# A change to a kernel

A Trainium2 kernel in Tile. Each change is traced through the code before it is run; then its result is given, and at the end why.

## The inputs

From the reference program:

~~~python
D_MODEL = 1024
BATCH = 1
SEQ = 256
DEPTH = 2
GRID_W = 64
CTX_LEN = 256
BLOCK = 128
WINDOW = 128
ROPE_THETA = 10000.0
EPS = 1e-6
NEG = -1e30
A_HEADS = 8
A_KV = 2
A_HD = 128
B_HEADS = 8
B_KV = 2
B_HD = 128
C_HEADS = 4
C_DK = 256
C_DV = 512
D_FF = 4 * D_MODEL
N_MOD = 6
A_Q = A_HEADS * A_HD
A_KVW = A_KV * A_HD
B_Q = B_HEADS * B_HD
B_KVW = B_KV * B_HD
C_QK = C_HEADS * C_DK
C_V = C_HEADS * C_DV
IN_SIZES = (A_Q, A_KVW, A_KVW, B_Q, B_KVW, B_KVW, C_QK, C_QK, C_V, C_V, D_MODEL, D_MODEL, D_MODEL)
IN_WIDTH = sum(IN_SIZES)
kernel_name = "hybrid_parallel_gqa_window_retention_dit"
_drawn_inputs = setup_inputs
def setup_inputs(seed: int = 0) -> dict:
    key = jax.random.key(seed)
    ks = jax.random.split(key, 24)
    f32 = jnp.float32
    nrm = lambda k, shape, fan: jax.random.normal(k, shape, f32) * (fan ** -0.5)
    gain = lambda k, shape: 1.0 + 0.05 * jax.random.normal(k, shape, f32)
    gamma0 = 1.0 - 2.0 ** (-5.0 - jnp.arange(C_HEADS, dtype=f32))
    base_logit = jnp.log(gamma0) - jnp.log1p(-gamma0)
    return {
        "x": jax.random.normal(ks[0], (BATCH, SEQ, D_MODEL), f32),
        "c": jax.random.normal(ks[1], (BATCH, D_MODEL), f32),
        "ctx": jax.random.normal(ks[2], (BATCH, CTX_LEN, D_MODEL), f32),
        "c_ctx": jax.random.normal(ks[3], (D_MODEL,), f32),
        "w_ada": 0.5 * nrm(ks[4], (DEPTH, D_MODEL, N_MOD * D_MODEL), D_MODEL),
        "b_ada": 0.02 * jax.random.normal(ks[5], (DEPTH, N_MOD * D_MODEL), f32),
        "norm1_g": gain(ks[6], (DEPTH, D_MODEL)),
        "norm2_g": gain(ks[7], (DEPTH, D_MODEL)),
        "w_in": nrm(ks[8], (DEPTH, D_MODEL, IN_WIDTH), D_MODEL),
        "qn_g": gain(ks[9], (DEPTH, A_HD)),
        "kn_g": gain(ks[10], (DEPTH, A_HD)),
        "sink": jax.random.normal(ks[11], (DEPTH, B_HEADS), f32),
        "ret_logit": base_logit + 0.1 * jax.random.normal(ks[12], (DEPTH, 2, C_HEADS), f32),
        "ret_norm_g": gain(ks[13], (DEPTH, C_V)),
        "w_pa": nrm(ks[14], (DEPTH, A_Q, D_MODEL), A_Q),
        "w_pb": nrm(ks[15], (DEPTH, B_Q, D_MODEL), B_Q),
        "w_pc": nrm(ks[16], (DEPTH, C_V, D_MODEL), C_V),
        "w_o": nrm(ks[17], (DEPTH, D_MODEL, D_MODEL), D_MODEL),
        "w_ff1": nrm(ks[18], (DEPTH, D_MODEL, D_FF), D_MODEL),
        "w_ff2": nrm(ks[19], (DEPTH, D_FF, D_MODEL), D_FF),
        "final_g": gain(ks[20], (D_MODEL,)),
    }
def setup_inputs(seed=0):
    import zlib
    import numpy as np
    out = dict(_drawn_inputs(seed))
    spreads = {}
    factors = {'norm1_g': 3.631,
     'qn_g': 8.0,
     'kn_g': 8.0,
     'sink': 64.0,
     'ret_norm_g': 7.444,
     'norm2_g': 3.882}
    for name, (base, spread) in spreads.items():
        noise = np.random.default_rng([zlib.crc32(name.encode()), seed]).standard_normal(out[name].shape)
        drawn = base * np.exp(spread * noise) if base else spread * noise
        out[name] = __import__('jax').numpy.asarray(drawn.astype(out[name].dtype))
    for name, factor in factors.items():
        out[name] = (out[name] * factor).astype(out[name].dtype)
    return out
~~~

## The kernel

This version passes the check below. Parts that the changes do not touch are left out, as marked.

~~~python
import numpy as np
import concourse.bass as bass
import concourse.tile as tile
from concourse import mybir
F32 = mybir.dt.float32
F32R = mybir.dt.float32r
I32 = mybir.dt.int32
AF = mybir.ActivationFunctionType
ALU = mybir.AluOpType
AX = mybir.AxisListType
P = 128
D = 1024
KT = D // P
LAT = 256
CTX = 256
TOK = LAT + CTX
DEPTH = 2
GRID_W = 64
EPS = 1e-6
NEG = -1e30
HD = 128
C_HEADS = 4
FF = 4 * D
A_Q, A_K, A_V = 0, 1024, 1280
B_Q, B_K, B_V = 1536, 2560, 2816
C_Q, C_K, C_V, C_G = 3072, 4096, 5120, 7168
G_A, G_B, G_C = 9216, 10240, 11264
N_UNITS = DEPTH * 200 + 16 + 32 + 48 + 6
RAW_BUFS = 6
AHEAD = 3
S_AHEAD = 3
NE = 4
G_STAT = 1
G_SPREAD = 3
G_MID = 2
G_AHEAD = 2
A0 = 5
EARLY = 2
STAT = 0
SPREAD = 1
WARM2 = 3
SPOT = 1
LATE = 5
S_BADA = 0
S_N1 = S_BADA + DEPTH * 48
S_N2 = S_N1 + DEPTH * 8
S_FG = S_N2 + DEPTH * 8
S_QN = S_FG + 8
S_KN = S_QN + DEPTH
S_C = S_KN + DEPTH
S_RN = S_C + 16
S_SINK = S_RN + DEPTH * 16
S_LOGIT = S_SINK + DEPTH * 8
S_N = S_LOGIT + DEPTH * 8
T_ID = 0
T_SEL = 128
T_COSA = T_SEL + 2
T_SINA, T_COSC, T_SINC = T_COSA + 256, T_COSA + 512, T_COSA + 768
T_D = T_COSA + 1024
T_N = T_D + 384
class Pair:
    def __init__(self, h, l):
        self.h, self.l = h, l
    def cols(self, a, b):
        return Pair(self.h[:, a:b], self.l[:, a:b])
class Unit:
    def __init__(self, kind, mat, layer, ks, col):
        self.desc = (kind, mat, layer, tuple(ks), col)
        self.raw = self.pair = None
        self.eng = None
        self.n = 768 if kind == "K" else 1024
class Item:
    def __init__(self, units, run, split=True, need=None):
        self.units, self.run, self.split, self.need = units, run, split, need
class Builder:
    def __init__(self, tc, stream, xT, cvec, small, tabs, out, pools):
        self.tc, self.nc = tc, tc.nc
        self.T, self.S, self.V = tc.nc.tensor, tc.nc.scalar, tc.nc.vector
        self.stream, self.xT, self.cvec, self.small_d, self.tabs_d, self.out = stream, xT, cvec, small, tabs, out
        self.pool, self.stp, self.ps, self.const = pools
        self.units = []
        self.items = []
        self.side = []
        self.now = 0
        self.forced = 0
        self.limit = 2
    def s2(self, dt=F32, shape=(128, 512), name="s2"):
        return self.pool.tile(list(shape), dt, tag="s2", name=name)
    def p4(self, shape=(128, 2, 512), name="p4"):
        return self.pool.tile(list(shape), F32R, tag="p4", name=name)
    def st(self, n, name="st"):
        return self.stp.tile([128, 8], F32, tag="st", name=name)[:, 0:n]
    def bank(self, tag, name=None):
        return self.ps.tile([128, 512], F32, tag=tag, name=name or tag)
    def pair(self, n, wide=False):
        if n == TOK or wide:
            t = self.p4(name="pair")
        else:
            t = self.s2(F32R, (128, 2, 256), name="pairs")
        return Pair(t[:, 0, 0:n], t[:, 1, 0:n])
    def split(self, pair, src, eng=None):
        self.S.activation(out=pair.h, in_=src, func=AF.Copy)
        (eng or self.V).tensor_tensor(out=pair.l, in0=src, in1=pair.h.bitcast(F32), op=ALU.subtract)
    def mm3(self, out, w, x, first, last):
        mm = self.T.matmul
        mm(out, lhsT=w.h, rhs=x.h, start=first, stop=False)
        mm(out, lhsT=w.h, rhs=x.l, start=False, stop=False)
        mm(out, lhsT=w.l, rhs=x.h, start=False, stop=last)
    def rsqrt(self, src, n, mult):
        V = self.V
# ... lines 111 to 122 left out
    def col_stats(self, sq, n, bank="S"):
        ps = self.bank(bank, "stat")
        for t in range(n // 128):
            self.T.matmul(ps[:, t:t + 1], lhsT=sq[:, t * 128:(t + 1) * 128], rhs=self.ones[:, 0:1], start=True, stop=True)
        return ps[:, 0:n // 128]
    def spread(self, r, n, bank="S"):
        dg = self.s2(name="diag")
        R = self.bank(bank, "R")
        for t in range(n // 128):
            c = slice(t * 128, (t + 1) * 128)
            self.V.tensor_scalar(out=dg[:, c], in0=self.ident, scalar1=r[:, t:t + 1], scalar2=None, op0=ALU.mult)
            self.T.matmul(R[:, c], lhsT=self.ones, rhs=dg[:, c], start=True, stop=True)
        return R
    def load_to(self, n):
        n = min(n, len(self.units))
        while self.loaded < n:
            u = self.units[self.loaded]
            u.raw = self.pool.tile([128, 1024], F32, tag="raw", name="raw")
            self.nc.sync.dma_start(out=u.raw[:, 0:u.n], in_=self.stream[self.loaded][:, 0:u.n])
            self.loaded += 1
    def split_to(self, n):
        n = min(n, len(self.units))
        while self.done < n:
            u = self.units[self.done]
            self.load_to(self.done + 1)
            if u.split:
                H, L = self.p4((128, 1024), "wh"), self.p4((128, 1024), "wl")
                u.pair = Pair(H, L)
                self.split(u.pair.cols(0, u.n), u.raw[:, 0:u.n], u.eng)
            self.done += 1
            self.load_to(self.done + RAW_BUFS)
    def push(self, fn, delay=None, cond=None):
        self.side.append((self.now + (self.delay if delay is None else delay), cond, fn))
    def side_step(self, force=False):
        for i, (t, cond, fn) in enumerate(self.side):
            if (force or t <= self.now) and (cond is None or cond()):
                del self.side[i]
                fn()
                return True
        return False
class Layers(Builder):
    def setup(self):
        nc, V, S, T = self.nc, self.V, self.S, self.T
        c = self.const
        self.small = c.tile([128, S_N], F32, name="small")
        self.tabs = c.tile([128, T_N], F32, name="tabs")
# ... lines 169 to 177 left out
        self.ones = c.tile([128, 128], F32, name="ones")
        V.memset(self.ones, 1.0)
        self.warm(26)
        self.sT = c.tile([128, 8, 32], F32, name="sT")
        V.memset(self.sT, 0.0)
        cc = self.small[:, S_C:S_C + 16]
        th = c.tile([128, 16], F32, name="th")
# ... lines 185 to 187 left out
        self.mods = [c.tile([128, 6, 8, 2], F32, name=f"mods{l}") for l in range(DEPTH)]
        self.G = [c.tile([128, 2, 8, 2], F32, name=f"G{l}") for l in range(DEPTH)]
        self.g1h = [c.tile([128, 8, 2], F32, name=f"g1h{l}") for l in range(DEPTH)]
    def warm(self, n):
        ps = self.bank("S", "warm")
        for _ in range(n):
            self.T.matmul(ps[:, 0:128], lhsT=self.ones, rhs=self.ones, start=True, stop=True)
    def load_tables(self):
        self.nc.sync.dma_start(out=self.tabs[:, T_COSA:T_N], in_=self.tabs_d[:, T_COSA:T_N])
        self.nc.sync.dma_start(out=self.small[:, S_RN:S_N], in_=self.small_d[:, S_RN:S_N])
    def setup_late(self):
        V, S, c = self.V, self.S, self.const
        self.mask = c.tile([128, 384], F32, name="mask")
# ... lines 201 to 204 left out
        self.gnh = c.tile([128, DEPTH * 16], F32, name="gnh")
        V.tensor_scalar(out=self.gnh, in0=self.small[:, S_RN:S_RN + DEPTH * 16], scalar1=0.5, scalar2=None, op0=ALU.mult)
        self.nsink = c.tile([128, DEPTH * 8], F32, name="nsink")
# ... lines 208 to 210 left out
        t = [c.tile([128, n], F32, name=f"ls{i}") for i in range(4)]
        self.lg = c.tile([128, n], F32, name="lg")
        self.nlg = c.tile([128, n], F32, name="nlg")
        self.lg256 = c.tile([128, n], F32, name="lg256")
# ... lines 215 to 228 left out
    def load_x(self):
        self.X = [self.s2(name=f"x{k}") for k in range(KT)]
        for k in range(KT):
            self.nc.sync.dma_start(out=self.X[k], in_=self.xT[k])
    def bada(self, l, md):
        return self.small[:, S_BADA + l * 48 + md * 8:S_BADA + l * 48 + md * 8 + 8]
    def ada_fine(self, l, k, units):
        T, V = self.T, self.V
        ps = self.bank("S", "adaf")
        for j, u in enumerate(units):
            for i in range(4):
                T.matmul(ps[32 * i:32 * i + 32, 0:256], lhsT=self.sT[:, 4 * j + i, :], rhs=u.raw[:, i * 256:(i + 1) * 256],
                         start=(j == 0), stop=(j == 1), tile_position=(0, 32 * i))
        cp = self.s2(name="adac")
        self.S.activation(out=cp[:, 0:256], in_=ps[:, 0:256], func=AF.Copy)
        return ps, cp
    def ada_fine_end(self, l, k, ps, cp):
        T, V = self.T, self.V
        for c in range(2):
            T.matmul(ps[:, 256 + 2 * c:258 + 2 * c], lhsT=cp[:, c * 128:(c + 1) * 128], rhs=self.sel, start=True, stop=True)
        for md in range(2):
            V.tensor_scalar(out=self.mods[l][:, md, k, :], in0=ps[:, 256 + 2 * md:258 + 2 * md], scalar1=self.bada(l, md)[:, k:k + 1],
                            scalar2=None, op0=ALU.add)
        self.ada_gain(l, 0, k)
    def ada_gain(self, l, which, k, n=2):
        o = (S_N1, S_N2)[which] + l * 8 + k
        self.V.tensor_scalar(out=self.G[l][:, which, k, 0:n], in0=self.mods[l][:, 1 + 3 * which, k, 0:n], scalar1=1.0,
                             scalar2=self.small[:, o:o + 1], op0=ALU.add, op1=ALU.mult)
    def ada_factors(self):
        self.sb = {}
        for r in range(2):
            for j in range(2):
                c, t = self.s2(name="cb"), self.s2(name="ct")
                self.nc.scalar.dma_start(out=c, in_=self.cvec[:, r, j * 512:(j + 1) * 512])
                self.S.activation(out=t, in_=c, func=AF.Tanh, scale=0.5)
                self.V.scalar_tensor_tensor(out=c, in0=t, scalar=1.0, in1=c, op0=ALU.add, op1=ALU.mult)
                self.sb[r, j] = c
    def ada_items(self, l, md):
        hold = {}
        rs = range(2) if l == 0 or md < 2 else range(1)
        def step(f, u):
            def run():
                E, V = self.nc.gpsimd, self.V
                if f == 0:
                    hold["acc"] = self.const.tile([128, 2, 2, 8], F32, tag="adaacc", name="adaacc", bufs=2)
                for r in rs:
                    for j in range(2):
                        junk = u.raw[:, j * 512:(j + 1) * 512] if r == rs[-1] else self.s2(name="junk")
                        V.scalar_tensor_tensor(out=junk, in0=u.raw[:, j * 512:(j + 1) * 512], scalar=0.5, in1=self.sb[r, j],
                                               op0=ALU.mult, op1=ALU.mult, accum_out=hold["acc"][:, r, j, f:f + 1])
                self.prefetch()
                if f == 7:
                    end()
# ... lines 282 to 296 left out
    def prefetch(self):
        n, i = 0, self.at
        while i < len(self.units) and n < AHEAD:
            n += self.units[i].split
            i += 1
        self.split_to(i)
    def acc_begin(self):
        self.acc, self.nr, self.nR = {}, {}, {}
    def acc_add(self, k, a, b):
        x, n = self.X[k][:, a:b], b - a
        if a not in self.acc:
            self.acc[a] = self.s2(name="acc")[:, 0:n]
            self.S.activation(out=self.acc[a], in_=x, func=AF.Square)
        else:
            sq = self.s2(name="sq")[:, 0:n]
            self.S.activation(out=sq, in_=x, func=AF.Square)
            self.V.tensor_tensor(out=self.acc[a], in0=self.acc[a], in1=sq, op=ALU.add)
    def norm_stat(self, a, b):
        n = b - a
        self.nr[a] = self.rsqrt(self.col_stats(self.acc[a], n), n // 128, 1.0 / D)
    def norm_spread(self, a, b):
        if a not in self.nr:
            self.norm_stat(a, b)
        if a not in self.nR:
            self.nR[a] = self.spread(self.nr[a], b - a)
        return self.nR[a]
    def make_h(self, l, which, k, a, b, n):
        V, S, R = self.V, self.S, self.nR[a]
# ... lines 325 to 336 left out
    def f_item(self, mat, l, ks, col, xs, n, evac, need=None, tag="pj"):
        u = Unit("F", mat, l, ks, col)
        def run():
            ps = self.bank(tag)
            for i in range(len(ks)):
                self.f_mm(ps, u, i, xs(i), 0, n, len(ks))
            self.prefetch()
            evac(ps[:, 0:n])
        it = Item([u], run, need=need)
        it.f = (u, len(ks), n, evac, xs)
        return it
    def f_mm(self, ps, u, i, x, a, b, nk):
        w = u.pair.cols(i * 128, (i + 1) * 128)
        self.mm3(ps[:, a:b], w, x.cols(a, b), i == 0, i == nk - 1)
    def group_item(self, its, prepare, parts, mid=None):
# ... lines 352 to 360 left out
            def prep(k, a, b):
                for c, d in parts:
                    if a <= c and d <= b and not (c == 0 and k < self.made):
                        prepare(k, c, d)
# ... lines 365 to 387 left out
    def late_item(self, l, its, evac):
        units = [u for it in its for u in it.units]
        tags = ["pj", "pj", "pj", "T", "T", "O", "pj", "pj"]
        def run():
            pss = []
            for i, it in enumerate(its):
# ... lines 394 to 398 left out
                if i == SPREAD:
                    R = self.s2(name="Rs")[:, 0:LAT]
# ... lines 401 to 409 left out
    def make_hg(self, l, k):
        S, V = self.S, self.V
        t = self.p4(name="hg")
        H, L = t[:, 0, 0:LAT + 2], t[:, 1, 0:LAT + 2]
        x, G, sh = self.X[k][:, 0:LAT], self.G[l][:, 1, k, 0:1], self.mods[l][:, 3, k, 0:1].to_broadcast([128, 2])
        S.activation(out=H[:, 0:LAT], in_=x, func=AF.Copy, scale=G)
        V.scalar_tensor_tensor(out=L[:, 0:LAT], in0=x, scalar=G, in1=H[:, 0:LAT].bitcast(F32), op0=ALU.mult, op1=ALU.subtract)
        self.split(Pair(H[:, LAT:LAT + 2], L[:, LAT:LAT + 2]), sh)
        self.hg[k] = Pair(H, L)
# ... lines 419 to 421 left out
        def run():
            with self.tc.manual_schedule():
                begin()
            self.setup_late()
            self.prefetch()
            for it, ps in zip(its, pss):
                it.f[3](ps)
            self.ada_factors()
# ... lines 430 to 496 left out
    def rope_c(self, x1, x2):
        V = self.V
        t, u = self.s2(name="rc"), self.s2(name="rc2")
        a, b = x1[:, 0:LAT], x2[:, 0:LAT]
        V.tensor_tensor(out=t[:, 0:256], in0=a, in1=self.cosC, op=ALU.mult)
        V.tensor_tensor(out=t[:, 256:512], in0=b, in1=self.sinC, op=ALU.mult)
        V.tensor_tensor(out=u[:, 0:256], in0=a, in1=self.sinC, op=ALU.mult)
        V.tensor_tensor(out=u[:, 256:512], in0=b, in1=self.cosC, op=ALU.mult)
        V.tensor_tensor(out=a, in0=t[:, 0:256], in1=t[:, 256:512], op=ALU.subtract)
        V.tensor_tensor(out=b, in0=u[:, 0:256], in1=u[:, 256:512], op=ALU.add)
    def c_head(self, l, h, nq):
        S, V, T = self.S, self.V, self.T
# ... lines 509 to 525 left out
        def g_evac(e):
            def evac(ps):
                t = self.s2(name="sg")[:, 0:nq]
                S.activation(out=t, in_=ps, func=AF.Tanh, scale=0.5)
                V.scalar_tensor_tensor(out=t, in0=t, scalar=1.0, in1=ps, op0=ALU.add, op1=ALU.mult)
                st["g"][e] = t
            return evac
        st["vt"] = [None, None]
        def v_dst(c):
            def dst(b):
                if c == 0:
                    st["vt"][b] = (self.p4((128, 2, 512), "vh"), self.p4((128, 2, 512), "vl"))
                st["v"] += 1
                H, L = st["vt"][b]
                return Pair(H[:, :, c * 256:(c + 1) * 256], L[:, :, c * 256:(c + 1) * 256])
            return dst
# ... lines 542 to 567 left out
        def pv_step(b):
            ss = self.st(2)
            pss = []
            for x in range(2):
# ... lines 572 to 574 left out
                for j in js:
                    H, L = st["vt"][j // 2]
# ... lines 577 to 588 left out
        def t_step(e):
            ps = self.bank("T", "ot")
            for tt in range(nq // 128):
                T.transpose(ps[:, tt * 128:(tt + 1) * 128], st["o"][tt][:, e * 128:(e + 1) * 128], self.ident)
            t = self.s2(name="yc")[:, 0:nq]
            c = l * 16 + h * 4 + e
            V.scalar_tensor_tensor(out=t, in0=ps[:, 0:nq], scalar=self.gnh[:, c:c + 1], in1=st["g"][e], op0=ALU.mult, op1=ALU.mult)
            p = self.pair(nq)
            self.split(p, t)
            self.yc[h * 4 + e] = p
            if e < 3:
                self.push(lambda: t_step(e + 1))
        hx = lambda i: self.h[i]
        K = range(KT)
# ... lines 603 to 607 left out
    def y_gate(self, h):
        return None if h < 2 else (lambda: self.pc01_done)
    def c_decay(self, l, h, st):
        S, V = self.S, self.V
        f, b = (l * 2 + 0) * 4 + h, (l * 2 + 1) * 4 + h
        lgf, lgb = self.lg[:, f:f + 1], self.lg[:, b:b + 1]
        LL = self.const_d.tile([128, 384], F32, tag="LL", name="LL")
        LC = self.const_d.tile([128, 384], F32, tag="LC", name="LC")
# ... lines 616 to 627 left out
    def rope_ab(self, x):
        V = self.V
        r = self.s2(name="rp")
        a = x[:, 0:LAT]
        self.nc.gpsimd.tensor_tensor(out=r[:, 0:256], in0=a, in1=self.cosA, op=ALU.mult)
        V.tensor_tensor(out=r[0:64, 256:512], in0=a[64:128], in1=self.sinA[64:128], op=ALU.mult)
        V.tensor_tensor(out=r[64:128, 256:512], in0=a[0:64], in1=self.sinA[0:64], op=ALU.mult)
        V.tensor_tensor(out=a, in0=r[:, 0:256], in1=r[:, 256:512], op=ALU.add)
    def ab_kv(self, l, br):
        S, V = self.S, self.V
        kv = {"k": [None, None], "v": [None, None]}
        def k_evac(g):
            def evac(ps):
                x = self.s2(name="kx")
                if br == "A":
                    S.activation(out=x, in_=ps, func=AF.Copy, scale=self.small[:, S_KN + l:S_KN + l + 1])
                    sq = self.s2(name="ksq")
                    S.activation(out=sq, in_=ps, func=AF.Square)
                    self.rope_ab(x)
                    self.push(lambda: k_norm(g, x, sq))
                else:
                    S.activation(out=x, in_=ps, func=AF.Copy)
                    self.rope_ab(x)
                    k_done(g, x)
            return evac
        def k_norm(g, x, sq):
            r = self.rsqrt(self.col_stats(sq, TOK, "O"), 4, 1.0 / HD)
            self.push(lambda: k_norm2(g, x, r))
        def k_norm2(g, x, r):
            R = self.spread(r, TOK, "O")
            V.tensor_tensor(out=x, in0=x, in1=R, op=ALU.mult)
            k_done(g, x)
        def k_done(g, x):
            p = self.pair(TOK)
            self.split(p, x)
            kv["k"][g] = p
        def v_dst(b):
            t = self.p4((128, 2, 2, 256), "vab")
            kv["v"][b] = Pair(t[:, 0], t[:, 1])
            return kv["v"][b]
# ... lines 668 to 672 left out
    def ab_head(self, l, br, h, nq, kv):
        S, V, T = self.S, self.V, self.T
# ... lines 675 to 678 left out
        def q_evac(ps):
            x = self.s2(name="qx")[:, 0:nq]
            if br == "A":
                S.activation(out=x, in_=ps, func=AF.Copy, scale=self.small[:, S_QN + l:S_QN + l + 1])
                st["sq"] = self.s2(name="qsq")[:, 0:nq]
                S.activation(out=st["sq"], in_=ps, func=AF.Square)
            else:
                S.activation(out=x, in_=ps, func=AF.Copy)
            self.rope_ab(x)
            st["q"] = self.pair(nq)
            self.split(st["q"], x)
            self.push(lambda: s_step(0), cond=ready)
        def s_step(b):
            if br == "A" and b == 0:
                stat = self.col_stats(st["sq"], nq, "O")
            pss = []
            if b == 0:
                for x in range(2):
                    ps = self.bank("S", "s")
                    self.mm3(ps, st["q"].cols(x * 128, (x + 1) * 128), kv["k"][g], True, True)
                    pss.append(ps)
            else:
                ps = self.bank("S", "s")
                for x in range(2):
                    tt = 2 + x
                    self.mm3(ps[:, x * 256:(x + 1) * 256], st["q"].cols(tt * 128, (tt + 1) * 128), kv["k"][g].cols(LAT, TOK), True, True)
                    pss.append(ps[:, x * 256:(x + 1) * 256])
            if br == "A" and b == 0:
                r = self.rsqrt(stat, nq // 128, 1.0 / HD)
                st["sc"] = self.st(nq // 128)
                V.tensor_scalar(out=st["sc"], in0=r, scalar1=scale, scalar2=None, op0=ALU.mult)
            nm, den = self.st(2), self.st(2)
            for x in range(2):
                if br == "B" and b == 0:
                    off = 128 if x == 0 else 0
                    V.tensor_tensor(out=pss[x][:, 0:256], in0=pss[x][:, 0:256], in1=self.mask[:, off:off + 256], op=ALU.add)
                V.tensor_reduce(out=nm[:, x:x + 1], in_=pss[x], axis=AX.X, op=ALU.max, negate=True)
            if br == "A":
                sc = st["sc"][:, 2 * b:2 * b + 2]
                V.tensor_tensor(out=nm, in0=nm, in1=sc, op=ALU.mult)
            else:
                c = l * 8 + h
                V.tensor_scalar(out=nm, in0=nm, scalar1=scale, scalar2=self.nsink[:, c:c + 1], op0=ALU.mult, op1=ALU.min)
                es = self.st(2)
                S.activation(out=es, in_=nm, func=AF.Exp, bias=self.small[:, S_SINK + c:S_SINK + c + 1])
            pt = self.s2(name="p") if b else None
            for x in range(2):
                p = pt[:, x * 256:(x + 1) * 256] if b else self.s2(name="p")
                S.activation(out=p, in_=pss[x], func=AF.Exp, bias=nm[:, x:x + 1], scale=(sc[:, x:x + 1] if br == "A" else scale),
                             accum_out=den[:, x:x + 1])
                st["p"][2 * b + x] = p
            if br == "B":
                V.tensor_tensor(out=den, in0=den, in1=es, op=ALU.add)
            V.reciprocal(out=den, in_=den)
            for x in range(2):
                p = st["p"][2 * b + x]
                S.activation(out=p, in_=p, func=AF.Copy, scale=den[:, x:x + 1])
            if b == 0 and nq == TOK:
                self.push(lambda: s_step(1))
            else:
                self.push(lambda: t_step(0))
        st["pt"] = {}
        def turn(js, n):
            ps = self.bank("T", "pt")
            for x, j in enumerate(js):
                for tt in range(n // 128):
                    src = st["p"][tt][:, j * 128:(j + 1) * 128] if tt < 2 else st["p"][tt][:, (j - 2) * 128:(j - 1) * 128]
                    T.transpose(ps[:, x * n + tt * 128:x * n + (tt + 1) * 128], src, self.ident)
            t = self.p4(name="pt")
            p = Pair(t[:, 0], t[:, 1])
            self.split(p, ps)
            for x, j in enumerate(js):
                st["pt"][j] = p.cols(x * n, (x + 1) * n)
        def t_step(i):
            if nq == TOK:
                if i == 0:
                    turn((2,), TOK)
                    turn((3,), TOK)
                    self.push(lambda: t_step(1))
                else:
                    turn((0, 1), LAT)
                    self.push(pv_step)
            else:
                turn((0, 1), LAT)
                turn((2, 3), LAT)
                self.push(pv_step)
        def pv_step():
            ps = self.bank("O", "pv")
            for j in (2, 3, 0, 1):
                p = st["pt"][j]
                n = nq if j >= 2 else LAT
                vv = kv["v"][j // 2]
                c = slice(g * 128, (g + 1) * 128)
                v = Pair(vv.h[:, j % 2, c], vv.l[:, j % 2, c])
                self.mm3(ps[:, 0:n], v, p, j == 2, j == 1)
            p = self.pair(nq)
            self.split(p, ps[:, 0:nq])
            self.yab[br][h] = p
        return self.f_item("w_in", l, range(KT), (A_Q if br == "A" else B_Q) + h * 128, lambda i: self.h[i], nq, q_evac)
    def layer(self, l):
        S, V, T = self.S, self.V, self.T
        full = l < DEPTH - 1
        nq = TOK if full else LAT
        add = self.items.extend
        K = range(KT)
        hx = lambda i: self.h[i]
        def start():
            self.hg = [None] * KT
            self.l = l
            self.yc = [None] * 16
            self.yab = {"A": [None] * 8, "B": [None] * 8}
            self.pc01_done = False
            self.y = [None] * KT
            self.gate = {}
            self.delay = 1 if full else 2
        def gate_item(name, col, m):
            def evac(ps):
                t = self.s2(name="gate")[:, 0:nq]
                S.activation(out=t, in_=ps, func=AF.Tanh, scale=0.5)
                self.gate[name, m] = t
            return self.f_item("w_in", l, K, col + m * 128, hx, nq, evac)
        def y_tile(m):
            if full:
                self.y[m] = self.s2(name="y")
            else:
                self.y[m] = self.X[m][:, LAT:TOK]
            return self.y[m]
        def pc_item(half, m):
            def evac(ps):
                if half == 0:
                    S.activation(out=y_tile(m), in_=ps, func=AF.Copy)
                    if m == 7:
                        self.pc01_done = True
                else:
                    V.tensor_tensor(out=self.y[m], in0=ps, in1=self.y[m], op=ALU.add)
                    V.scalar_tensor_tensor(out=self.y[m], in0=self.gate["c", m], scalar=1.0, in1=self.y[m], op0=ALU.add, op1=ALU.mult)
            e0 = half * 8
            return self.f_item("w_pc", l, range(e0, e0 + 8), m * 128, lambda i: self.yc[e0 + i], nq, evac,
                               need=lambda: all(self.yc[e0:e0 + 8]))
        def pab_item(br, m):
            def evac(ps):
                t = self.s2(name="pab")[:, 0:nq]
                V.scalar_tensor_tensor(out=t, in0=self.gate[br, m], scalar=1.0, in1=ps, op0=ALU.add, op1=ALU.mult)
                V.tensor_tensor(out=self.y[m], in0=self.y[m], in1=t, op=ALU.add)
                if br == "B":
                    p = self.pair(nq)
                    self.split(p, self.y[m])
                    self.y[m] = p
            return self.f_item("w_pa" if br == "A" else "w_pb", l, K, m * 128, lambda i: self.yab[br][i], nq, evac,
                               need=lambda: all(self.yab[br]))
        parts = [(0, LAT), (LAT, TOK)] if full else [(0, LAT)]
        def resid(m, ps, gain, a, b):
            for r in range(2):
                c, d = max(a, r * LAT), min(b, (r + 1) * LAT)
                if c < d:
                    V.scalar_tensor_tensor(out=self.X[m][:, c:d], in0=ps[:, c:d], scalar=gain[:, m, r:r + 1], in1=self.X[m][:, c:d],
                                           op0=ALU.mult, op1=ALU.add)
        def wo_part(m, ps, a, b):
            resid(m, ps, self.g1h[l], a, b)
            if m == 0 and a == 0:
                self.acc_begin()
            self.acc_add(m, a, b)
            if not full:
                self.make_hg(l, m)
        def wo_item(m):
            def evac(ps):
                for a, b in parts:
                    wo_part(m, ps, a, b)
            it = self.f_item("w_o", l, K, m * 128, lambda i: self.y[i], nq, evac, need=lambda: (l, 2) in self.ada_done)
            it.m = m
            return it
        C = [self.c_head(l, h, nq) for h in range(C_HEADS)]
        kvA, kvB = self.ab_kv(l, "A"), self.ab_kv(l, "B")
        qA = [self.ab_head(l, "A", h, nq, kvA) for h in range(8)]
        qB = [self.ab_head(l, "B", h, nq, kvB) for h in range(8)]
        ga, gb, gc = ([gate_item(n, c, m) for m in range(8)] for n, c in (("A", G_A), ("B", G_B), ("c", G_C)))
        pa, pb = ([pab_item(n, m) for m in range(8)] for n in "AB")
        pc = [[pc_item(i, m) for m in range(8)] for i in range(2)]
        wo = [wo_item(m) for m in range(8)]
        def prep1(k, a, b):
            if k == 0:
                self.norm_spread(a, b)
            self.make_h(l, 0, k, a, b, TOK)
        if full:
            seq1 = C[0]["kq"] + C[0]["g"][:2]
        else:
            seq1 = C[0]["kq"][:2] + kvA["kit"] + kvB["kit"]
        if l == 0:
            fine = [[Unit("AF", "w_ada", 0, range(4 * j, 4 * j + 4), k * 128) for j in range(2)] for k in range(KT)]
            cols = tuple(it.units[0].desc[4] for it in seq1)
            g1 = self.start_item(seq1, fine, [Unit("K", "w_in", 0, (k,), cols) for k in range(KT)])
        else:
            g1 = self.group_item(seq1, prep1, [(0, LAT), (LAT, TOK)])
        run0 = g1.run
        def run1():
            start()
            run0()
        g1.run = run1
        add([g1])
        seq = []
        for h in range(C_HEADS):
            s = C[h]["kq"] + C[h]["g"] + C[h]["v"]
            if h == 2:
                s = C[h]["kq"] + C[h]["g"] + pc[0] + C[h]["v"]
            seq += [it for it in s if it not in seq1]
        seq += [it for it in kvA["kit"] + kvA["vit"] + kvB["kit"] + kvB["vit"] if it not in seq1]
        for m in range(8):
            seq += [gc[m], pc[1][m]]
        if full:
            seq += [qA[0], qA[1], ga[0], qA[2], qA[3], ga[1], qA[4], qA[5], ga[2], qA[6], qA[7], ga[3], ga[4], ga[5], ga[6], ga[7]]
            seq += pa
            seq += [qB[0], qB[1], gb[0], qB[2], qB[3], gb[1], qB[4], qB[5], gb[2], qB[6], qB[7], gb[3], gb[4], gb[5], gb[6], gb[7]]
        else:
            zip2 = lambda *x: [i for t in zip(*x) for i in t]
            seq += zip2(qA, ga) + zip2(qB, pa) + gb
        if full:
            r = pb[0].run
            def with_x():
                self.load_x()
                r()
            pb[0].run = with_x
        def hooks(which):
            def spread():
                self.norm_spread(0, LAT)
                self.made = EARLY
                for k in range(EARLY):
                    self.make_h(*which, k, 0, LAT, TOK)
            return {1: lambda: self.norm_stat(0, LAT), 2: spread}
        if full:
            wo[4:] = [self.split_item(wo[4:], parts, lambda it, ps, a, b: wo_part(it.m, ps, a, b), hooks((l, 1)))]
        seq += pb + wo
        if l == 0:
            ada = [it for md in (2, 4, 3, 5) for it in self.ada_items(0, md)]
            out = []
            for i, it in enumerate(seq):
                out.append(it)
                if i >= 16 and i % 2 == 0 and ada:
                    out.append(ada.pop(0))
            assert not ada
            seq = out
        add(seq)
        hid = {}
        def ff1_out(i, src, bias=0.0):
            t = self.s2(name="rl")[:, 0:nq]
            S.activation(out=t, in_=src, func=AF.Relu, bias=bias)
            S.activation(out=t, in_=t, func=AF.Square)
            hid[i] = self.pair(nq, True)
            self.split(hid[i], t)
        def ff1_late(i, ps, R):
            t, b = self.s2(name="lt")[:, 0:LAT], self.st(1)
            V.tensor_tensor(out=t, in0=ps[:, 0:LAT], in1=R, op=ALU.mult)
            V.tensor_copy(out=b, in_=ps[:, LAT:LAT + 1])
            ff1_out(i, t, b)
        def ff1_item(c, i):
            def evac(ps):
                ff1_out(i, ps)
            return self.f_item("w_ff1", l, K, (c * 8 + i) * 128, hx, nq, evac)
        def ff2_item(c, m):
            def evac(ps):
                if c < 3:
                    resid(m, ps, self.mods[l][:, 5], 0, nq)
                else:
                    for a, b in parts:
                        ff2_part(m, ps, a, b)
            it = self.f_item("w_ff2", l, range(c * 8, c * 8 + 8), m * 128, lambda i: hid[i], nq, evac)
            it.m = m
            return it
        def ff2_part(m, ps, a, b):
            resid(m, ps, self.mods[l][:, 5], a, b)
            if m == 0 and a == 0:
                self.acc_begin()
            self.acc_add(m, a, b)
        def prep2(k, a, b):
            if k == 0:
                self.norm_spread(a, b)
            self.make_h(l, 1, k, a, b, nq)
        f1 = [[ff1_item(c, i) for i in range(8)] for c in range(4)]
        f2 = [[ff2_item(c, m) for m in range(8)] for c in range(4)]
        first = self.group_item(f1[0][:6], prep2, parts, self.ada_factors) if full else self.late_item(l, f1[0], ff1_late)
        if not full:
            for it in wo + f1[0][1:6:2]:
                pass
        seq = [first] + (f1[0][6:] if full else []) + f2[0]
        for c in range(1, 4):
            seq += f1[c] + f2[c]
        if full:
            seq[-4:] = [self.split_item(f2[3][4:], parts, lambda it, ps, a, b: ff2_part(it.m, ps, a, b), hooks((l + 1, 0)))]
        if full:
            ada = [it for md in (1, 0, 2, 4, 3, 5) for it in self.ada_items(l + 1, md)]
            out = []
            for i, it in enumerate(seq):
                out.append(it)
                if ada and i >= A0:
                    out.append(ada.pop(0))
            assert not ada
            seq = out
        add(seq)
    def finish(self):
        R = self.norm_spread(0, LAT)
        for a, b in ((0, 4), (4, 6), (6, 8)):
            t = self.pool.tile([128, 4, LAT], F32, tag="p4", name="out")
            for k in range(a, b):
                self.V.scalar_tensor_tensor(out=t[:, k - a], in0=self.X[k][:, 0:LAT], scalar=self.small[:, S_FG + k:S_FG + k + 1],
                                            in1=R[:, 0:LAT], op0=ALU.mult, op1=ALU.mult)
            self.nc.sync.dma_start(out=self.out[:, a:b], in_=t[:, 0:b - a])
    def go(self):
        self.ada_done = set()
        self.h = [None] * KT
        self.made = 0
        self.setup()
        for l in range(DEPTH):
            self.layer(l)
        for it in self.items:
            for u in getattr(it, "order", it.units):
                u.split = it.split and u.desc[0] != "AF"
                self.units.append(u)
            it.end = len(self.units)
        self.loaded = self.done = 0
        for it in self.items:
            while it.need and not it.need():
                self.forced += 1
                assert self.side_step(force=True), "a dependence that nothing meets"
            self.at = it.end
            if not hasattr(it, "order"):
                self.split_to(it.end)
            it.run()
            for _ in range(self.limit):
                if not self.side_step():
                    break
            self.now += 1
        while self.side:
            assert self.side_step(force=True)
        self.finish()
        assert self.done == len(self.units) == N_UNITS, (self.done, len(self.units))
        return [u.desc for u in self.units]
def build(nc, stream, xT, cvec, small, tabs, out):
    with tile.TileContext(nc) as tc:
        with tc.tile_pool(name="const", bufs=1) as const, tc.tile_pool(name="main", bufs=1) as pool, \
                tc.tile_pool(name="st", bufs=24) as stp, \
                tc.tile_pool(name="ps", bufs=1, space=bass.MemoryType.PSUM) as ps, \
                tc.manual_schedule(engines={mybir.EngineType.SP}):
            b = Layers(tc, stream, xT, cvec, small, tabs, out, (_Main(pool), stp, _Psum(ps), const))
            b.const_d = const
            order = b.go()
            print("forced side steps:", b.forced, "free", tile.free_sbuf_bytes_per_partition(tc))
    return order
class _Main:
    BUFS = {"s2": 27, "p4": 32, "raw": RAW_BUFS}
    def __init__(self, pool):
        self.pool = pool
    def tile(self, shape, dt, tag, name, bufs=None):
        return self.pool.tile(shape, dt, tag=tag, name=name, bufs=self.BUFS[tag])
class _Psum(_Main):
    BUFS = {"pj": 3, "S": 2, "T": 2, "O": 1}
def _tables():
    t = np.zeros((128, T_N), np.float32)
    pos = np.arange(LAT)
    row, col = (pos // GRID_W).astype(np.float32), (pos % GRID_W).astype(np.float32)
    def angles(dim):
        n = dim // 4
        inv = np.float32(10000.0) ** (-np.arange(n, dtype=np.float32) / np.float32(n))
        return np.concatenate([row[:, None] * inv, col[:, None] * inv], axis=-1).astype(np.float32).T
    a = angles(HD)
    ca, sa = np.cos(a, dtype=np.float32), np.sin(a, dtype=np.float32)
    t[:, T_COSA:T_COSA + 256] = np.concatenate([ca, ca])
    t[:, T_SINA:T_SINA + 256] = np.concatenate([sa, -sa])
    a = angles(256)
    t[:, T_COSC:T_COSC + 256] = np.cos(a, dtype=np.float32)
    t[:, T_SINC:T_SINC + 256] = np.sin(a, dtype=np.float32)
    t[:, T_D:T_D + 384] = np.arange(384)[None, :] - 128 - np.arange(128)[:, None]
    t[:, T_ID:T_ID + 128] = np.eye(128)
    for j in range(4):
        t[32 * j, T_SEL] = t[32 * j + 1, T_SEL + 1] = 1.0
    return t
def _pack(desc, ins):
    kind, mat, l, ks, col = desc
    w = ins[mat][l]
    if kind == "AT":
        return w[:, col:col + 128].T
    if kind == "K":
        r = w[ks[0] * 128:(ks[0] + 1) * 128]
        return np.concatenate([r[:, c:c + 128] for c in col] + [np.zeros((128, 256), np.float32)], axis=1)
    rows = [w[k * 128:(k + 1) * 128] for k in ks]
    if kind == "F":
        return np.concatenate([r[:, col:col + 128] for r in rows], axis=1)
    if kind == "V":
        return np.concatenate([r[:, col:col + 256] for r in rows], axis=1)
    return np.concatenate([r[:, c:c + 128] for r in rows for c in (col, 1024 + col)], axis=1)
def kernel(**ins):
    import concourse.bacc as bacc
    from concourse.bass_utils import run_bass_kernel_spmd
    ins = {k: np.asarray(v) for k, v in ins.items()}
    nc = bacc.Bacc("TRN2", target_bir_lowering=False, num_devices=1, dynamic_dma_scratch_size=1024)
    def dram(name, shape, kind="ExternalInput"):
        return nc.dram_tensor(name, shape, F32, kind=kind).ap()
    xT = np.concatenate([ins["x"][0], ins["ctx"][0]], axis=0).T.reshape(KT, P, TOK)
    tile_cols = lambda a, n: a.reshape(n, 128).T
    bc = lambda a: np.broadcast_to(a.reshape(1, -1), (128, a.size))
    cc = np.stack([tile_cols(ins["c"][0], 8), tile_cols(ins["c_ctx"], 8)], axis=2).reshape(128, 16)
    small = np.concatenate([
        tile_cols(ins["b_ada"], DEPTH * 48), tile_cols(ins["norm1_g"], DEPTH * 8), tile_cols(ins["norm2_g"], DEPTH * 8),
        tile_cols(ins["final_g"], 8), tile_cols(ins["qn_g"], DEPTH), tile_cols(ins["kn_g"], DEPTH),
        cc, tile_cols(ins["ret_norm_g"], DEPTH * 16), bc(ins["sink"]), bc(ins["ret_logit"])], axis=1)
    cvec = np.broadcast_to(np.stack([ins["c"][0], ins["c_ctx"]])[None], (128, 2, D))
    arrays = {"x_t": xT, "cvec": cvec, "small": small, "tabs": _tables()}
    order = build(nc, dram("stream", (N_UNITS, 128, 1024)), dram("x_t", xT.shape), dram("cvec", cvec.shape), dram("small", small.shape),
                  dram("tabs", arrays["tabs"].shape), dram("out", (P, KT, LAT), "ExternalOutput"))
    arrays["stream"] = np.stack([_pack(d, ins) for d in order])
    arrays = {k: np.ascontiguousarray(v) for k, v in arrays.items()}
    r = run_bass_kernel_spmd(nc, [arrays], core_ids=[0])
    return np.ascontiguousarray(r.results[0]["out"].transpose(2, 1, 0).reshape(1, LAT, D))
~~~

## The check

Each version is built for the chip and then run in the instruction-level simulator with its race detector on. The run must end, and the outputs must be finite and agree with the reference within bounds. A version can fail by a data race, a semaphore race, a deadlock, NaN or inf, wrong values, a read of memory that it has not written, or a refusal by the build. The simulator fills memory that was never written with NaN and refuses most reads of bytes that still belong to an earlier tile. Tile gives a tile its slot at its first write; tiles of one tag take their slots in the order in which the code first writes them, while other ready work may be reordered; a deadlock over slots is found when the kernel is built.

## Change 1, to the kernel above

~~~diff
--- before.py
+++ after.py
@@ -890,7 +890,7 @@
             seq += [qB[0], qB[1], gb[0], qB[2], qB[3], gb[1], qB[4], qB[5], gb[2], qB[6], qB[7], gb[3], gb[4], gb[5], gb[6], gb[7]]
         else:
             zip2 = lambda *x: [i for t in zip(*x) for i in t]
-            seq += zip2(qA, ga) + zip2(qB, pa) + gb
+            seq += zip2(qA, qB) + ga + pa + gb
         if full:
             r = pb[0].run
             def with_x():
~~~

### Trace

1. The single hunk is in `layer`, in the `else` branch, so only layer 1 (`full` false, `nq = LAT = 256`, `self.delay = 2`). The item order changes from qA0,ga0,…,qA7,ga7,qB0,pa0,…,qB7,pa7,gb0..7 to qA0,qB0,…,qA7,qB7,ga0..7,pa0..7,gb0..7. No instruction, shape or operand is new. Touched: the lifetimes of tiles in tags s2 (27), p4 (32), st (24), PSUM pj (3), S (2), T (2), O (1), the side queue, and the stream order.

2. Does the weight stream follow? `order = build(...)` returns `[u.desc for u in self.units]`, and `arrays["stream"]` is packed from it. The same 40 items remain, so `N_UNITS` holds.

3. Is every name written before it is read? `pab_item` reads `self.gate[br, m]`; ga0..7 precede pa0..7, and gb0..7 precede `pb`. `self.y[m]` comes from the earlier pc items. `yab` is guarded by `need=lambda: all(self.yab[br])`. `s_step(0)` has `cond=ready`; `ready` is in the left-out lines of ab_head, and the kv items did not move. A before B in `y[m]` is kept, since `pb` follows `pa`.

4. Which tag holds a head's result? `pv_step` does `p = self.pair(nq)`. With n=256, not wide, `pair` takes `self.s2(F32R, (128, 2, 256), name="pairs")`. So each `yab` tile costs one s2 slot. In the full layer n is TOK and it goes to p4, so only layer 1 has this load.

5. Long-lived s2 tiles during this stretch:
- `X[0..7]`: 8 slots, from `load_x`, read until `finish`. `y[m]` is `self.X[m][:, LAT:TOK]` until pb, costing nothing more.
- `yab["A"][h]`: every pa item reads all 8 through `xs(i)`, so the last reader is pa7's matmul.
- `yab["B"][h]`: last reader is pb7.
- `gate["A", m]`: `self.s2(name="gate")`, read only in pa[m]'s evac.
- `self.h` (make_h, left out), `self.sb`, `yc`: counted as zero here, so the total is a lower bound.

6. The passing order, as a check on the count. After zip2(qA, ga): 8 X + 8 yabA + 8 gateA = 24, leaving 3. That is tight against 27 but possible, because the last heads' transients run while some yabA do not exist yet. Then each pa[m] frees gateA[m] while yabB appears one by one; pa7 frees all 8 yabA before gb. At the end of gb: 8 X + 8 yabB + 8 gateB = 24 again. The count agrees with the constant 27 and shows the interleave keeps the sum at about 24.

7. New order, side queue. Each head pushes three steps for nq=256: `s_step(0)`, `t_step(0)`, `pv_step`, each with delay 2, at most `self.limit = 2` steps per item. Take qA0 at now=0. Head i's s_step is ready at i+2, t_step about i+4, pv_step about i+6. Sixteen heads give 48 steps, demanded at 3 per item against 2 served, so a backlog grows. From now=2 to now=23 (ga7) there are 22 items, at most 44 steps. `side_step` scans the list in push order, so heads finish roughly in order A0,B0,A1,B1,….

8. pa0 has `need=all(self.yab["A"])`, and `go` forces side steps until A7's pv_step has run. A7 is head 14 of 0..15. Each B head h≤6 is pushed before A7, and its successor steps are appended before A7's, so yabB0..6 are written in code order before yabA7. Before pa0's first matmul the code has therefore first-written: 8 X + 8 yabA + 7 yabB + 8 gateA = 31 s2 tiles.

9. Can any of the 31 be released earlier? X lives to `finish`. yabB lives to pb7. gateA[m] is released by pa[m]'s evac, which needs pa[m]'s matmuls over all 8 yabA, and which first writes `t = self.s2(name="pab")`, a further s2 tile ordered after all 31. yabA is released after pa7's matmuls; pa0..2 fill the three pj banks, and pa3 needs a bank freed by pa0's evac, which needs the "pab" slot. Since tiles of one tag are first written in code order, reordering cannot skip ahead. The 28th long-lived tile waits for a release that depends on itself or on a later s2 tile: a cycle. Even with three fewer B results, 28 exceeds 27.

10. Remaining places. p4: "pt" tiles, weight pairs and kv pairs are short-lived or unchanged. st: `nm`, `den`, `es`, `sc` die inside `s_step`. PSUM "O": `col_stats` and `pv` are each consumed within their step. S and T banks are likewise emptied inside their step. None forms an earlier fault.

11. Weighing. Data flow and values would stay right, but s2 demand reaches at least 31 against 27 slots on printed lines alone, and left-out tiles can only add. This is certain on every schedule and is met at build time, before any simulation. The forecast is a slot deadlock found by the build.

Verdict before the run: it deadlocks (chance of passing: 3 in 100).

### Result

The version deadlocked.

~~~text
DeadlockException: Deadlock detected!
Tile pv_17375 (needed by I-17376, InstMatmult from kernel.py::106) is waiting for a slot of tag 'O' of pool 'ps' (bufs=1); all of that tag's slots are held by pv_17359.
Tile pairs_17372 (needed by I-17373, InstActivation from kernel.py::102) is waiting for a slot of tag 's2' of pool 'main' (bufs=27); all of that tag's slots are held by gate_16794, gate_16880, gate_16954, gate_17040, gate_17105, gate_17179, gate_17244, gate_17309, pairs_16053, pairs_16153, pairs_16306, pairs_16484, pairs_16582, pairs_16760, pairs_16969, pairs_17071, pairs_17194, pairs_17259, pairs_17340, x0_7788, x1_7789, x2_7790, x3_7791, x4_7792, x5_7793, x6_7794, x7_7795.
Tile wh_17566 (needed by I-17568, InstActivation from kernel.py::102) is waiting for a slot of tag 'p4' of pool 'main' (bufs=32); all of that tag's slots are held by pair_11413, pair_11419, pair_11498, pair_11528, pair_11656, pair_11691, pair_11726, pair_11761, pt_17202, pt_17210, pt_17267, pt_17275, pt_17316, pt_17324, pt_17348, pt_17356, vab_14813, vab_14816, vab_14937, vab_14940, wh_17173, wh_17238, wh_17303, wh_17448, wh_17482, wh_17516, wl_17174, wl_17239, wl_17304, wl_17449, wl_17483, wl_17517.
Tile pj_17541 (needed by I-17542, InstMatmult from kernel.py::106) is waiting for a slot of tag 'pj' (without tag= or offset=, a tile's tag is its name) of pool 'ps' (bufs=3); all of that tag's slots are held by pj_17423, pj_17457, pj_17491.
Tile raw_17570 (needed by I-17571, InstDMACopy from kernel.py::141) is waiting for a slot of tag 'raw' (without tag= or offset=, a tile's tag is its name) of pool 'main' (bufs=6); all of that tag's slots are held by raw_17177, raw_17242, raw_17307, raw_17452, raw_17486, raw_17520.
If the tiles on a line above must be live at the same time, raise bufs= for their tag or give some of them another tag.
  line 1084, in kernel: order = build(nc, dram("stream", (N_UNITS, 128, 1024)), dram("x_t", xT.shape), dram("cvec", cvec.shape), dram("small", small.shape),
[cut]
~~~

## Trying a fix

Steps 8 and 9 found it. Tag 's2' of 27 is held by 8 `x`, 8 `gate` and 11 `pairs` tiles. `pairs_17372` waits; `pv_17375` waits behind `pv_17359`. Repair: pair each gate with its reader, and serve three side steps so that pending heads do not pile up.

~~~diff
--- before.py
+++ after.py
@@ -891,5 +891,10 @@
         else:
             zip2 = lambda *x: [i for t in zip(*x) for i in t]
-            seq += zip2(qA, qB) + ga + pa + gb
+            q0 = qA[0].run
+            def with_limit():
+                self.limit = 3
+                q0()
+            qA[0].run = with_limit
+            seq += zip2(qA, qB) + zip2(ga, pa) + gb
         if full:
             r = pb[0].run
~~~

With three side steps per item the s2 peak is 26: at `qA[7]`, 8 X, 8 results, 4 `p`, 3 waiting and 3 in `q_evac`; later 8 X, 16 results, one gate and one `pab`. In p4, 16 `h` and kv tiles, 6 weight tiles and 6 `pt` tiles make 28 of 32. The `gb` part returns to 24 in s2. The risk is a tile kept alive by a left-out line, since s2 has one slot to spare. Chance of passing: 85 in 100.

The patched version passed the check.

The run confirms that the new item order and the limit of three together close the slot deadlock; no chip ran the patched version. It cures the fault for the check. The peaks of 26 and 28 were not measured, and the p4 count leans on left-out lines. The patch keeps the A and B heads interleaved but gives up the block of eight A gates before `pa`. `self.limit = 3` stays set for the rest of layer 1, and neither part was run alone.

## Why change 1 failed

The deciding rule is the check's statement on slot order: tiles of one tag are first written in code order, so a tile cannot wait for a release that depends on a later tile of its tag. The counts come from the code.

Before the change, `zip2(qB, pa)` placed one `pa` item after each B head. Each `pa` item released an A gate while the B results were still appearing, and the last one released the A results before `gb`.

On a chip. The build stops while the instructions are being ordered, so no program exists and nothing reaches a chip.

The trace in hindsight. Steps 8 and 9 decided it, and the message bears them out.

Step 9's "pa0..2 fill the three pj banks" agrees with the message: `pj_17423`, `pj_17457` and `pj_17491`, numbered after `pv_17375`, hold all three slots, since a bank is taken at the first matmul, which reads only A0's result. The block likely comes earlier than the "pab" slot: if pairs alternate A0, B0 and so on, the twelve written or waiting leave out A6 and A7, so no pa matmul group completes.

Step 5 counted `self.h`, `self.sb` and `yc` as zero, with make_h left out; the message shows none among the s2 holders. Step 3 rested on the left-out `ready`. Step 7's alternating finish order was an estimate. The patched version passed with all sixteen results still in s2, which shows that interleaving the heads was not at fault by itself.

To carry over. When items are reordered in a kernel whose results sit in a tag with fixed `bufs`, count the long-lived tiles of that tag first written before the first item that can free any of them, including work forced by a `need` condition, and compare with `bufs`. Check which tag a helper such as `pair` picks for the width in that branch.
